# A change to a kernel

A Trainium2 kernel in raw Bass. Each change is traced through the code before it is run; then its result is given, and at the end why.

## The inputs

From the reference program:

~~~python
D_MODEL = 1024
BATCH = 1
SEQ = 1024
DEPTH = 1
DEC_BATCH = 8
DEC_SEQ = 4
PAST_LEN = 512
PAGE_SIZE = 128
NSA_HEADS = 8
NSA_KV_HEADS = 2
NSA_GROUP = NSA_HEADS // NSA_KV_HEADS
NSA_HEAD_DIM = 64
NSA_WIDTH = NSA_HEADS * NSA_HEAD_DIM
NSA_KV_WIDTH = NSA_KV_HEADS * NSA_HEAD_DIM
CMP_BLOCK = 32
CMP_STRIDE = 16
CMP_HIDDEN = 2 * NSA_HEAD_DIM
SEL_BLOCK = 64
SEL_TOPN = 16
WINDOW = 512
GLA_HEADS = 4
GLA_KEY_WIDTH = D_MODEL // 2
GLA_VAL_WIDTH = D_MODEL
GLA_DK = GLA_KEY_WIDTH // GLA_HEADS
GLA_DV = GLA_VAL_WIDTH // GLA_HEADS
GLA_GATE_RANK = 16
GLA_GATE_TAU = 16.0
GLA_CHUNK = 32
Q_BLOCK = 128
NORM_EPS = 1e-6
NEG_INF = -1e30
TINY = 1e-30
FORCE_BONUS = 1e4
IN_SIZES = (NSA_WIDTH, 6 * NSA_KV_WIDTH, 3 * NSA_HEADS, NSA_WIDTH, GLA_KEY_WIDTH, GLA_KEY_WIDTH, GLA_VAL_WIDTH, GLA_GATE_RANK, GLA_VAL_WIDTH, 2 * D_MODEL)
D_IN = NSA_WIDTH * 2 + 6 * NSA_KV_WIDTH + 3 * NSA_HEADS + 2 * GLA_KEY_WIDTH + 2 * GLA_VAL_WIDTH + GLA_GATE_RANK + 2 * D_MODEL
~~~

The reference program's inputs, by name, type and shape:

~~~text
x_prompt: float32 [1, 1024, 1024]
x_sample: float32 [8, 4, 1024]
cache_k_cmp: float32 [1, 40, 128, 2, 64]
cache_v_cmp: float32 [1, 40, 128, 2, 64]
cache_k_slc: float32 [1, 40, 128, 2, 64]
cache_v_slc: float32 [1, 40, 128, 2, 64]
cache_k_win: float32 [1, 8, 512, 2, 64]
cache_v_win: float32 [1, 8, 512, 2, 64]
state_gla: float32 [1, 8, 4, 128, 256]
page_table: int32 [8, 4]
norm_g: float32 [1, 1024]
w_in: float32 [1, 1024, 6952]
phi_k_pe: float32 [1, 32, 64]
phi_k_w1: float32 [1, 2048, 128]
phi_k_w2: float32 [1, 128, 64]
phi_v_pe: float32 [1, 32, 64]
phi_v_w1: float32 [1, 2048, 128]
phi_v_w2: float32 [1, 128, 64]
gla_alpha_up: float32 [1, 16, 512]
gla_alpha_b: float32 [1, 512]
gla_norm_g: float32 [1, 256]
w_branch_a: float32 [1, 512, 1024]
w_branch_b: float32 [1, 1024, 1024]
w_out: float32 [1, 1024, 1024]
final_norm_g: float32 [1024]
~~~

## The kernel

This version passes the check below. Parts that the changes do not touch are left out, as marked.

~~~python
from contextlib import ExitStack
import concourse.bass as bass
from concourse import mybir
F32 = mybir.dt.float32
FR = mybir.dt.float32r
I32 = mybir.dt.int32
ALU = mybir.AluOpType
ACT = mybir.ActivationFunctionType
AX = mybir.AxisListType.X
P = 128
D = 1024
KT = D // P
# ... lines 13 to 17 left out
TOK = SEQ + ST
# ... lines 19 to 36 left out
def hybrid_step(nc, a, outs):
# ... lines 38 to 47 left out
    def sem(name):
        if name not in sem_names:
            sem_names[name] = spare.pop() if spare else ctx.enter_context(
                nc.semaphore(name if stage == 0 else f"{name}_{stage}"))
        return sem_names[name]
# ... lines 53 to 68 left out
    with ctx:
        ps = ctx.enter_context(nc.psum_tensor("ps", [P, 8, 512], F32))
# ... lines 71 to 77 left out
        HH = 7232
# ... lines 79 to 126 left out
        def w_cols(src, c0, n=P):
            return [(slice(0, P), 0, n, src.rearrange("(k p) c -> p k c", p=P)[:, :, c0:c0 + n])]
        def w_pair(c0, r):
            return [(slice(0, P), HD * g, HD, vin[:, :, c0 + 256 * g + HD * r:c0 + 256 * g + HD * r + HD])
# ... lines 131 to 134 left out
        tiles = [Tile("key", j, w_cols(w_in, C_KV + P * c)) for j, c in enumerate((0, 1, 2, 4, 3, 5))]
        NKEY = len(tiles)
        tiles += [Tile("q", r, w_pair(C_Q, r)) for r in range(R)]
        tiles += [Tile("ga", 0, [(slice(0, P), 0, HD, vin[:, :, C_GATE:C_GATE + HD]),
                                 (slice(0, P), HD, RANK, vin[:, :, C_AL:C_AL + RANK])], m=HD + RANK)]
# ... lines 140 to 146 left out
        tiles += [Tile("mb", f, w_cols(w_in, C_MRG + D + P * f)) for f in range(KT)]
        spilled = {(t.kind, t.i): n for n, t in enumerate(tiles[FIRST:])}
# ... lines 149 to 160 left out
        class Ring:
# ... lines 162 to 195 left out
            def products_of(self, kind, c, n, bank, xH, xL, start, stop):
# ... lines 197 to 199 left out
                for k in range(t.kt):
                    mm = nc.tensor.matmul(ps[0:t.m, bank, 0:NF], w[:, c % 2, t.m * k:t.m * k + t.m], x[n][:, k, :],
                                          start=start and k == 0, stop=stop and k == t.kt - 1)
                return mm
            def products(self, c, n, bank, xH, xL, k0=0, k1=KT):
                t = self.tiles[c]
                for k in range(k0, min(k1, t.kt)):
                    for i, (w, x) in enumerate(((self.wH, xH), (self.wH, xL), (self.wL, xH))):
                        mm = nc.tensor.matmul(ps[0:t.m, bank, 0:NF], w[:, c % 2, t.m * k:t.m * k + t.m],
# ... lines 209 to 217 left out
        x_all = at("x_all", [P, TILES, D], REST + 51456)
# ... lines 219 to 221 left out
        junk1 = at("junk1", [P, D], REST + 92416)
        grow1 = at("grow1", [1, D], REST + 101152)
# ... lines 224 to 250 left out
        def bias_rows(dve, link, kv):
# ... lines 252 to 254 left out
            for s in range(16):
# ... lines 256 to 258 left out
                else:
                    ins = nc.vector.scalar_tensor_tensor(out=bsumw[:, :], in0=w1[:, s, :], scalar=col, in1=bsumw[:, :],
                                                         op0=ALU.mult, op1=ALU.add)
# ... lines 262 to 289 left out
        def tiles_by(u):
            c, n, t, bank = unit_of(u)
# ... lines 292 to 300 left out
        def pe_units(pe, count=1):
            for u in units("pe", count):
                c, n, t, bank = unit_of(u)
# ... lines 304 to 309 left out
                ring.products(c, n, bank, hH, hL).then_inc(sem("u_done"), 1)
        def act_units(act, count=1, weights=True):
            for u in units("act", count):
                c, n, t, bank = unit_of(u)
# ... lines 314 to 316 left out
                nc.scalar.activation(stg[:, u % NSTG, :], ps[:, bank, 0:NF], func,
# ... lines 318 to 320 left out
        def dve_units(dve, count=1, weights=True):
            for u in units("dve", count):
                c, n, t, bank = unit_of(u)
                if t.kind in ("za", "zb"):
                    dve.wait_ge(sem("f_act"), u + 1)
                    z, x = stg[:, u % NSTG, :], ps[:, bank, 0:NF]
# ... lines 327 to 334 left out
        def sp_units(sp, count=1):
            for u in units("sp", count):
                c, n, t, bank = unit_of(u)
# ... lines 338 to 344 left out
        nth_turned = {t: n for n, t in enumerate((0, 1, 2, 3, 4, 5, 6, 8, 7), 1)}
# ... lines 346 to 362 left out
                mm.then_inc(sem("xT_done"), 1)
# ... lines 364 to 388 left out
                pe.wait_ge(sem("h_high"), 3)
# ... lines 390 to 403 left out
                pe.wait_ge(sem("h_high"), 6)
# ... lines 405 to 447 left out
        def _(pool):
# ... lines 449 to 476 left out
            for v, name in enumerate(("phi_k_pe", "phi_v_pe")):
# ... lines 478 to 488 left out
        def _(dve):
# ... lines 490 to 503 left out
                dve.wait_ge(sem("h_high"), nth_turned[t])
# ... lines 505 to 529 left out
            for q in range(NPAGES):
                rr = slice(32 * q, 32 * q + 32)
# ... lines 532 to 534 left out
                link(nc.vector.tensor_tensor(idx[rr, :], idx[rr, :], pbase[rr, :].to_broadcast([32, DB]), ALU.add))
# ... lines 536 to 554 left out
        def _(act):
            def squares(i):
                for t in range(*norm_groups[i]):
# ... lines 558 to 561 left out
                    nc.scalar.activation(junk1[0:n, 0:D], x_all[0:n, t, :], ACT.Square,
                                         accum_out=ssq[0:n, t:t + 1]).then_inc(sem("squares"), 1)
            def root(i):
                t0, t1 = norm_groups[i]
                act.wait_ge(sem("squares"), t1)
                nc.scalar.activation(rstd[:, t0:t1], ssq[:, t0:t1], ACT.Sqrt, bias=eps_col, scale=1.0 / D)\
                    .then_inc(sem("sd_ready"), 1)
            def high_of_h(t):
                act.wait_ge(sem("xT_done"), nth_turned[t])
                for x, c, w, off in pieces(t):
                    ins = nc.scalar.activation(hH[x][:, :, c:c + w], xT_of(t)[:, :, off:off + w], ACT.Copy)
                ins.then_inc(sem("h_high"), 1)
# ... lines 574 to 604 left out
            for c in range(FIRST):
# ... lines 606 to 612 left out
                if t.kind == "ga":
# ... lines 614 to 616 left out
                    continue
# ... lines 618 to 632 left out
        def _(sp):
# ... lines 634 to 647 left out
            def store_tokens():
                for j, (pd, sd) in enumerate(((p_kc, s_kc), (p_vc, s_vc), (p_ks, s_ks), (p_kw, s_kw),
# ... lines 650 to 685 left out
        def _(pe):
# ... lines 687 to 698 left out
            def hidden(st):
# ... lines 700 to 707 left out
                for s in range(16):
                    wH, wL = w1H[s // 8][:, s % 8, :], w1L[:, s, :]
                    c0 = ROW * (4 * (s % 2) + s // 2 % 4) + s // 8
                    for i, (w, x) in enumerate(((wH, xH), (wH, xL), (wL, xH))):
# ... lines 712 to 776 left out
        def keys_of(copy, eng, par, kv):
            if kv == 1:
                eng.wait_ge(sem("hid_done"), 1)
            for g in range(G):
                for i, n in enumerate((ROW, ROW - 1)):
# ... lines 782 to 797 left out
        def _(dve):
# ... lines 799 to 822 left out
            def row_tables():
# ... lines 824 to 832 left out
                link(nc.vector.tensor_scalar(hi, hi, -1, 126, ALU.mult, ALU.add))
                link(nc.vector.tensor_scalar(si, hi, 23, None, ALU.logical_shift_left))
                link(nc.vector.tensor_copy(sl_row, zcol[:, 2:3]))
                link(nc.vector.tensor_scalar(zcb, zcb, t_row, sl_row, ALU.add, ALU.mult))
# ... lines 837 to 861 left out
            for g in range(G):
                rows = slice(HD * g, HD * g + HD)
# ... lines 864 to 879 left out
            for g in range(G):
                rows = slice(HD * g, HD * g + NCP)
                c = slice(HD * g, HD * g + HD)
# ... lines 883 to 886 left out
        def _(act):
# ... lines 888 to 903 left out
            def activations(st):
# ... lines 905 to 912 left out
                for src, c0, n in spans:
                    for i, func in enumerate((ACT.Identity, ACT.Sigmoid)):
# ... lines 915 to 1059 left out
        S = at("S", [P, 3, DV], 146112)
# ... lines 1061 to 1073 left out
        mixH = at("mixH", [P, KT, TOK], HH, FR)
        ta_at = [99008] + [140864 + 4 * TOK * f for f in range(4)] + [119872 + 4 * TOK * f for f in range(3)]
        ta = [at(f"ta{f}", [P, TOK], ta_at[f]) for f in range(KT)]
        mixL = [at(f"mixL{f}", [P, TOK], ta_at[f], FR) for f in range(KT)]
# ... lines 1078 to 1082 left out
        woH = [at("woH0", [P, KT, 512], 82112, FR), at("woH1", [P, KT, 512], 44096, FR)]
        woL = [at("woL0", [P, KT, 512], 157920, FR), at("woL1", [P, KT, 512], 60480, FR)]
        xr = at("xr", [P, 3, D], 174816)
        yy = at("yy", [P, 3, D], 187104)
        fg = at("fg", [P, D], 199392)
        jk = at("jk", [P, D], 203488)
        fst = small[:, 136:160]
        mixS = at("mixS", [P, KT, 3 * ST], HH + 33792, FR)
        ysum = at("ysum", [ST, D], 132672)
# ... lines 1092 to 1095 left out
        merges = [Tile("wa", f, [(slice(HD * g, HD * g + HD), 0, P, wba[g, :, :, P * f:P * f + P]) for g in range(G)], kt=R)
# ... lines 1097 to 1106 left out
        pairs = [(6, 7), (0, 1), (2, 3), (4, 5)]
# ... lines 1108 to 1129 left out
        def wo_high(act, j):
            act.wait_ge(wo_sem(j), 16 if j in (5, 6) else 16 * min(j + 1, 6))
            nc.scalar.activation(woH[j // 4][:, :, P * (j % 4):P * (j % 4) + P],
                                 wo_raw(j).rearrange("p (k c) -> p k c", c=P), ACT.Copy).then_inc(sem("wo_high"), 1)
        def wo_low(dve, j):
            dve.wait_ge(sem("wo_high"), j + 1)
            c = slice(P * (j % 4), P * (j % 4) + P)
            nc.vector.tensor_tensor(woL[j // 4][:, :, c], wo_raw(j).rearrange("p (k c) -> p k c", c=P),
                                    woH[j // 4][:, :, c].bitcast(F32), ALU.subtract).then_inc(sem("wo_low"), 1)
# ... lines 1139 to 1175 left out
        def diagonal_products(h, t):
            i, bank, c0 = h % 2, t // 4, P * (t % 4)
            past = (qi[i][:, P * t + CH:P * t + P], Q1[i][:, t, :], Q2[i][:, t, :])
            for x in range(4):
                rows = slice(CH * x, CH * x + CH)
                here = slice(P * t + CH * x, P * t + CH * x + CH)
                if x < 3:
                    nc.tensor.matmul(ps[rows, bank, c0 + CH * (x + 1):c0 + P], ki[i][:, here], past[x],
                                     start=True, stop=True)
            for x in range(4):
                rows = slice(CH * x, CH * x + CH)
                here = slice(P * t + CH * x, P * t + CH * x + CH)
                mm = nc.tensor.matmul(ps[rows, bank, c0 + CH * x:c0 + CH * x + CH], ki[i][:, here], qd[i][:, here],
# ... lines 1189 to 1202 left out
        def turn_v(pe, h, p):
            bank, j = value_bank(h, p), turned_tile(h, p)
# ... lines 1205 to 1214 left out
            for f in range(2):
                if j < 4:
                    for t in range(2 * j, 2 * j + 2):
                        c0 = DV * (t % 2) + P * f
                        mm = nc.tensor.transpose(ps[:, bank, c0:c0 + P], gv_of(h)[:, f, P * t:P * t + P], ident[:, :])
                else:
                    for x in range(4):
                        mm = nc.tensor.matmul(ps[32 * x:32 * x + ST, bank, P * f:P * f + P], gv_of(h)[:, f, SEQ:TOK],
# ... lines 1223 to 1234 left out
        def sums(dve, h):
# ... lines 1236 to 1238 left out
            nc.vector.tensor_tensor_scan(bsum_of(h), resets[min(h, 2)][:, :], zl_of(h)[:, :], 0.0, ALU.mult, ALU.add)\
# ... lines 1240 to 1310 left out
        def turned(act, h, p):
            bank, j = value_bank(h, p), turned_tile(h, p)
# ... lines 1313 to 1315 left out
            if j < 4:
                ins = nc.scalar.activation(vh[h % 2][:, 2 * j:2 * j + 2, :],
                                           ps[:, bank, :].rearrange("p (t c) -> p t c", t=2), ACT.Copy)
            else:
                ins = nc.scalar.activation(vh[h % 2][:, PT, :], ps[:, bank, 0:DV], ACT.Copy)
# ... lines 1321 to 1335 left out
        def load_qk(sp, h):
# ... lines 1337 to 1339 left out
            for j, kind in enumerate(("gq", "gk")):
# ... lines 1341 to 1401 left out
        def _(pe):
# ... lines 1403 to 1437 left out
            def scores(m):
# ... lines 1439 to 1445 left out
                bank = 4 if upper(m) else 0
                for n, c, w, f in cuts[m]:
                    r, i, br = U[n]
                    k0 = first_key(n) + c
                    for g in range(G):
                        rows = slice(HD * g, HD * g + HD)
                        mm = nc.tensor.matmul(ps[:, bank + g, P * f:P * (f + w)], qT[rows, r, P * i:P * i + P],
# ... lines 1453 to 1498 left out
            def z_scores(u):
# ... lines 1500 to 1502 left out
                for b in range(NB):
                    rows = slice(32 * b, 32 * b + 32)
# ... lines 1505 to 1517 left out
            def z_values(u):
                gp, br = ZU[u]
                pe.wait_ge(sem("zPT_copied"), u + 1)
                if br == 2:
                    for b in range(NB):
                        rows = slice(32 * b, 32 * b + 32)
                        mm = nc.tensor.matmul(ps[rows, 3, 0:P], zPTc[0:NCS, gp, rows], vcs[:, NB * gp + b, :],
                                              start=True, stop=True)
                else:
                    n = PU.index(ZU[u])
                    pe.wait_ge(sem(f"vp_loaded{n % 2}"), 16 * NB * (n // 2 + 1))
                    for j in range(5):
                        for b in range(NB):
                            rows = slice(32 * b, 32 * b + 32)
# ... lines 1532 to 1616 left out
        def _(pool):
# ... lines 1618 to 1642 left out
            new = slice(PAST, NK)
            def first_biases():
# ... lines 1645 to 1649 left out
                link(nc.gpsimd.tensor_scalar(zx[:, :], zx[:, :], t_row, None, ALU.add))
                link(nc.gpsimd.tensor_scalar(zb[:, 0, :], zx[:, :], sl_row, None, ALU.mult))
                link(nc.gpsimd.tensor_scalar(zt_new[:, :], zx[:, new], 0.0, BIG, ALU.is_lt, ALU.mult))
                link(nc.gpsimd.tensor_tensor(zb[:, 0, new], zb[:, 0, new], zt_new[:, :], ALU.add))
                for gp in range(2):
                    link(nc.gpsimd.tensor_scalar(zt_new[:, :], bcols, float(-NB * gp), b_row, ALU.add, ALU.is_equal))
                    link(nc.gpsimd.tensor_scalar(zt_new[:, :], zt_new[:, :], -BIG, BIG, ALU.mult, ALU.add))
                    link(nc.gpsimd.tensor_tensor(znew[:, gp, :], zb[:, 0, new], zt_new[:, :], ALU.add))
                link(nc.gpsimd.tensor_scalar(zb[:, 1, :], zx[:, :], float(WIN), BIG, ALU.is_ge, ALU.mult))
                link(nc.gpsimd.tensor_tensor(zb[:, 1, :], zb[:, 1, :], zb[:, 0, :], ALU.add))
# ... lines 1660 to 1697 left out
        def _(dve):
# ... lines 1699 to 1702 left out
            def cmp_score(i):
# ... lines 1704 to 1708 left out
                nc.vector.tensor_tensor(t, ps[:, i % 2, :], cdist[:, i % 2, :], ALU.add).then_inc(sem("cmp_scored"), 1)
# ... lines 1710 to 1716 left out
            def cmp_weights(i):
# ... lines 1718 to 1725 left out
                link(nc.vector.tensor_reduce(l, v8(e), AX, ALU.add))
# ... lines 1727 to 1744 left out
            def score(m):
                for p in range(parts_to[m - 1] if m else 0, parts_to[m]):
# ... lines 1747 to 1759 left out
                    for g in range(G):
# ... lines 1761 to 1763 left out
                        nc.vector.tensor_tensor_reduce(
                            sP[:, g, P * (spot[n] + c):P * (spot[n] + c + w)], ps[:, 4 * upper(m) + g, P * f:P * (f + w)],
                            dist[:, b0:b0 + P * w], slope_of(r, g), 3e38 if c == 0 else low, ALU.add, ALU.min, low)\
# ... lines 1767 to 1784 left out
            def drain(j):
# ... lines 1786 to 1790 left out
                nc.vector.tensor_tensor(o, o, ps[:, 6 + j % 2, :], ALU.add).then_inc(sem("o_added"), 1)
            def decode_queries(r):
                dve.wait_ge(sem("Qb_zero"), 1)
                for g in range(G):
                    rows = slice(HD * g, HD * g + HD)
# ... lines 1796 to 1799 left out
            def z_score(u):
# ... lines 1801 to 1805 left out
                if br == 2:
                    nc.vector.tensor_tensor_reduce(zSc[:, gp, :], ps[:, 3, 0:NCS], zcb, 1.0, 3e38, ALU.add, ALU.min, low)\
# ... lines 1808 to 1810 left out
                link(nc.vector.tensor_tensor_reduce(zS[:, 0:PAST], ps[:, 3, :], zb[:, br, 0:PAST], 1.0, 3e38, ALU.add,
                                                    ALU.min, low))
                nc.vector.tensor_tensor_reduce(zS[:, PAST:NK], zN[:, 2 * gp + br, :], znew[:, gp, :], 1.0, low, ALU.add,
# ... lines 1814 to 1831 left out
            def output(u):
# ... lines 1833 to 1843 left out
                link(nc.vector.scalar_tensor_tensor(out=orow[:, gp, :], in0=ps[:, 3, 0:HD], scalar=w0,
                                                    in1=orow[:, gp, :], op0=ALU.mult, op1=ALU.add))
                nc.vector.scalar_tensor_tensor(out=orow[:, gp, :], in0=ps[:, 3, HD:P], scalar=w1,
                                               in1=orow[:, gp, :], op0=ALU.mult, op1=ALU.add)\
# ... lines 1848 to 1862 left out
            def head_part(t):
# ... lines 1864 to 1877 left out
                elif t == 15:
                    tail_sums(link, 0)
                    link(nc.vector.tensor_reduce(bmt4[:, :, :], own, AX, ALU.add))
                    link(nc.vector.tensor_reduce(bmt[:, :], bmt4[:, :, :], AX, ALU.add))
# ... lines 1882 to 2119 left out
        def _(pe):
            def core(h):
# ... lines 2122 to 2197 left out
                pe.wait_ge(sem("S0_loaded"), 16 * (h + 1))
                pe.wait_ge(sem("go_copied"), ncore * h + PT - 1)
                for q in range(2):
                    for x in range(4):
                        b = 4 * q + x
                        nc.tensor.matmul(ps[32 * x:32 * x + DS, 6, DV * q:DV * q + DV],
                                         qd[i][:, SEQ + DS * b:SEQ + DS * b + DS], state_of(h)[:, b, :],
                                         start=(q == 0), stop=False)
                pe.wait_ge(sem("sA_ready"), h + 1)
                pe.wait_ge(sem("go_copied"), ncore * h + PT)
                for q in range(2):
                    for x in range(4):
                        rows = slice(32 * x, 32 * x + ST)
                        mm = nc.tensor.matmul(ps[:, (3, 4, 5, 7)[x], DV * q:DV * q + DV], Km[rows, q, :], vh[i][rows, PT, :],
                                              start=True, stop=True)
                mm.then_inc(sem("su_done"), 1)
                for q in range(2):
                    for x in range(4):
                        b = 4 * q + x
                        mm = nc.tensor.matmul(ps[32 * x:32 * x + DS, 6, DV * q:DV * q + DV], ATs[:, DS * b:DS * b + DS],
                                              vh[i][0:ST, PT, :], start=False, stop=(q == 1))
                mm.then_inc(sem("go_done"), 1)
            for h in range(GH):
                core(h)
            def turn(p):
                f, j = divmod(p, 3)
                pe.wait_ge(sem("og_normed"), PT * (f // 2) + min(4 * j + 4, PT))
                if j == 2:
                    pe.wait_ge(sem("sample_normed"), f // 2 + 1)
                if p >= 2:
                    pe.wait_ge(sem("og_cut"), p - 1)
                for t in range(4 * j, min(4 * j + 4, TILES)):
                    n = rows_of(t)
                    mm = nc.tensor.transpose(ps[:, 6 + p % 2, P * (t % 4):P * (t % 4) + n],
                                             og[0:n, t, P * f:P * f + P], ident[0:n, 0:n])
                mm.then_inc(sem("ogT_done"), 1)
            def tile(c):
                t = merges[c]
                pe.wait_ge(sem("m_w_low"), c + 1)
                if c >= 2:
                    pe.wait_ge(sem("f_out"), c - 1)
                xH, xL = (thirds(x) for x in ((oH, oL) if t.kind == "wa" else (ogH, ogL)))
                pieces = [3 * f + j for f in turns[c] for j in range(3)] if t.kind == "wa" else []
                for n in range(3):
                    if c == 0 and n == 0:
                        mring.products(0, 0, 0, xH, xL, 0, R - 2)
                        for r in (R - 2, R - 1):
                            pe.wait_ge(sem("o_low"), r + 1)
                            mring.products(0, 0, 0, xH, xL, r, r + 1)
                        continue
                    if c == KT and n == 0:
                        pe.wait_ge(sem("og_low"), KT - 1)
                        mring.products(c, 0, 3 * (c % 2), xH, xL, 0, KT - 1)
                        pe.wait_ge(sem("og_low"), KT)
                        mring.products(c, 0, 3 * (c % 2), xH, xL, KT - 1, KT)
                        continue
                    mm = mring.products(c, n, 3 * (c % 2) + n, xH, xL)
                    if n == 2:
                        mm.then_inc(sem("m_f_done"), 1)
                    for p in pieces[len(pieces) * n // 3:len(pieces) * (n + 1) // 3]:
                        turn(p)
            pe.wait_ge(sem("o_low"), R - 2)
            tile(0)
            pe.wait_ge(sem("go_copied"), ncore * GH)
            pe.wait_ge(sem("sS_ready"), DB * GH)
            for c in range(1, 2 * KT):
                tile(c)
            def out_products(t, half, bank, ks):
                n = rows_of(t)
                for k in ks:
                    tok = slice(P * t, P * t + n)
                    for i, (m, w) in enumerate(((mixH[:, k, tok], woH), (mixH[:, k, tok], woL), (mixL[k][:, tok], woH))):
# ... lines 2270 to 2275 stand in the diff
                        mm = nc.tensor.matmul(ps[0:2 * ST, bank, :], mixS[:, k, ST * i:ST * i + 2 * ST], w[half][:, k, :],
                                              start=(k == 0 and i == 0), stop=(k == KT - 1 and i == 1))
                return mm
            pe.wait_ge(sem("wo_low"), 4)
            pe.wait_ge(sem("mix_low"), KT - 1)
            for t in range(4):
                if t >= 1:
                    pe.wait_ge(sem("f_out"), 2 * KT - 1 + (t == 3))
                out_products(t, 0, pairs[t][0], range(KT - 1))
            pe.wait_ge(sem("mix_low"), KT)
            for t in range(4):
                out_products(t, 0, pairs[t][0], [KT - 1])
            pe.wait_ge(sem("f_out"), 2 * KT)
            pe.wait_ge(sem("wo_low"), KT)
            for t in range(4):
                out_products(t, 1, pairs[t][1], range(KT)).then_inc(sem("y_done"), 1)
            for n, t in enumerate(order):
                if n < 4:
                    continue
                pe.wait_ge(sem("y_added"), n - 3)
                if t == PT:
                    pe.wait_ge(sem("mixS_ready"), KT + 2)
                    for half in range(2):
                        mm = sample_products(half, pairs[n % 4][half])
                    mm.then_inc(sem("y_done"), 1)
                    continue
# ... lines 2302 to 2307 stand in the diff
            def gated(r):
                pool.wait_ge(sem(f"oF_loaded{r}"), 32)
                nc.gpsimd.tensor_tensor(oF[:, r, 0:SEQ], oF[:, r, 0:SEQ], zaF[:, r, 0:SEQ], ALU.mult)\
                    .then_inc(sem("o_gated"), 1)
            def normed(h):
                pool.wait_ge(sem("g_rstd"), 1 if h + 1 < GH else 2)
                for t in range(PT):
                    nc.gpsimd.tensor_scalar(ogv[:, t, h, :], ogv[:, t, h, :], grv[:, t, h:h + 1], None, ALU.mult)\
                        .then_inc(sem("og_normed"), 1)
            pool.wait_ge(sem("S_ready"), PT * (GH - 1))
            pool.dma_start(p_gla[0, 0, GH - 2], S[:, PT % 3, :]).then_inc(sem("pgla_moved"), 16)
            for r in range(R):
                gated(r)
            pool.wait_ge(sem("o_low"), R)
            for h in range(GH):
                normed(h)
            pool.wait_ge(sem("ogT_done"), 3 * KT)
            nc.gpsimd.memset(mixS[:, :, 2 * ST:3 * ST].bitcast(F32), 0.0).then_inc(sem("mixS_ready"), 1)
            for f in range(KT):
                pool.wait_ge(sem("mix_low"), f + 1)
                nc.gpsimd.tensor_copy(mixS[:, f, 0:ST], mixL[f][:, SEQ:TOK].bitcast(F32)).then_inc(sem("mixS_ready"), 1)
        @block.vector
        def _(dve):
            link = linker(dve, "dve_link")
            def masked(h, j):
                dve.wait_ge(sem("at_done"), 2 * h + j + 1)
                if h == 0 and j == 0:
                    dve.wait_ge(sem("av_done"), ncut)
                tt(AT[:, 512 * j:512 * j + 512].rearrange("p (t i) -> p t i", t=4),
                   ps[:, j, :].rearrange("p (t i) -> p t i", t=4),
                   tri[:, :].unsqueeze(1).to_broadcast([P, 4, P]), ALU.mult).then_inc(sem("at_copied"), 1)
            def state(h, t):
                c = PT * h + t
                dve.wait_ge(sem("upd_done"), c + 1)
                dst, u = S[:, (t + 1) % 3, :], ps[:, (4, 5, 2, 3)[t % 4], 0:DV]
                if h == 0 and t == 0:
                    dve.wait_ge(sem("o_spilled"), 16 * (R - 1))
                if t >= 1:
                    dve.wait_ge(sem("go_done"), ncore * h + t - 1)
                    dve.wait_ge(sem("S_ready"), c)
                    if t == 1 and h >= 1:
                        dve.wait_ge(sem("pgla_stored"), 16 * min(h, GH - 2))
                        if h + 1 == GH:
                            dve.wait_ge(sem("pgla_moved"), 16)
                    ins = nc.vector.scalar_tensor_tensor(out=dst, in0=S[:, t % 3, :], scalar=decs[h % 2][:, t, 10:11],
                                                         in1=u, op0=ALU.mult, op1=ALU.add)
                else:
                    ins = nc.vector.tensor_copy(dst, u)
                ins.then_inc(sem("S_ready"), 1)
            def sample(h):
                dve.wait_ge(sem("sA_done"), h + 1)
                link(tt(Km[:, :, :], ps[:, 3, 0:P].unsqueeze(1).to_broadcast([P, 2, P]),
                        bmt[:, :].unsqueeze(2).to_broadcast([P, 2, P]), ALU.mult))
                tt(ATs[:, :], ps[0:ST, 3, 2 * P:2 * P + ST], tris[:, :], ALU.mult).then_inc(sem("sA_ready"), 1)
            def sample_states(h):
                dve.wait_ge(sem("su_done"), h + 1)
                for n in range(DB):
                    b = 4 * (n % 2) + n // 2
                    s = state_of(h)[:, b, :]
                    nc.vector.scalar_tensor_tensor(out=s, in0=s,
                                                   scalar=ebs_of(h)[:, DS * b + DS - 1:DS * b + DS],
                                                   in1=ps[:, (3, 4, 5, 7)[b % 4], DV * (b // 4):DV * (b // 4) + DV],
                                                   op0=ALU.mult, op1=ALU.add).then_inc(sem("sS_ready"), 1)
            def variance(i):
                part = norm_parts[i]
                link(nc.vector.tensor_scalar(part(grv), part(gsv), 1.0 / DV, EPS, ALU.mult, ALU.add))
                dve.sem_inc(sem("g_var"), 1)
            def inverse_sd(i):
                part = norm_parts[i]
                dve.wait_ge(sem("g_sd"), i + 1)
                nc.vector.reciprocal(part(grv), part(gsv)).then_inc(sem("g_rstd"), 1)
            def gate_samples(r):
# ... lines 2380 to 2458 left out
                    sums(dve, h + 2)
                sample_states(h)
            variance_after = [8 * GH + GH - 1, 8 * GH + GH]
            def cut(f):
                staged(dve, "zb", f)
                z = z_of("zb", f)
                for j in range(3):
                    w = min(512, TOK - 512 * j)
                    c = slice(512 * j, 512 * j + w)
                    dve.wait_ge(sem("ogT_done"), 3 * f + j + 1)
                    nc.vector.tensor_tensor(z[:, c], ps[:, 6 + (3 * f + j) % 2, 0:w], z[:, c], ALU.mult)\
                        .then_inc(sem("og_cut"), 1)
            def low_of_og(f):
                dve.wait_ge(sem("og_high"), f + 1)
                nc.vector.tensor_tensor(ogL[:, f, :], z_of("zb", f)[:, :], ogH[:, f, :].bitcast(F32),
                                        ALU.subtract).then_inc(sem("og_low"), 1)
            dve.wait_ge(sem("g_squares"), variance_after[0])
            variance(1)
            for c in range(KT):
                if c == 5:
                    dve.wait_ge(sem("sgla_stored"), 8 * DB * GH)
                for f in turns[c]:
                    cut(f)
                    low_of_og(f)
                staged(dve, "ma", c)
                dve.wait_ge(sem("m_f_done"), c + 1)
                nc.vector.tensor_tensor(split3(ta[c][:, :]), banks(c % 2), split3(z_of("ma", c)[:, :]), ALU.mult)\
                    .then_inc(sem("f_out"), 1)
                if c == 0:
                    inverse_sd(1)
                    dve.wait_ge(sem("g_squares"), variance_after[1])
                    variance(2)
                    inverse_sd(2)
                    dve.wait_ge(sem("og_moved"), 16 * DB * GH)
                    dve.wait_ge(sem("pgla_stored"), 16 * (GH - 1))
                mring.low(dve, c + 2)
            for f in range(KT):
                c = KT + f
                x = z_of("mb", f)[:, :]
                staged(dve, "mb", f)
                dve.wait_ge(sem("m_f_done"), c + 1)
                nc.vector.tensor_tensor(split3(x), banks(c % 2), split3(x), ALU.mult).then_inc(sem("f_out"), 1)
                dve.wait_ge(sem("f_out"), c + 1)
                nc.vector.tensor_tensor(x, x, ta[f][:, :], ALU.add).then_inc(sem("mixed"), 1)
                if f + 2 < KT:
                    mring.low(dve, c + 2)
                if f < 4:
                    wo_low(dve, f)
                dve.wait_ge(sem("mix_high"), f + 1)
                nc.vector.tensor_tensor(mixL[f][:, :], x, mixH[:, f, :].bitcast(F32), ALU.subtract)\
                    .then_inc(sem("mix_low"), 1)
            for j in range(4, KT):
                wo_low(dve, j)
            dve.wait_ge(sem("fg_loaded"), 16)
            def y_add(n):
                m, b = rows_of(order[n]), pairs[n % 4][0]
                dve.wait_ge(sem(f"xr_loaded{n % 3}"), 16 * (n // 3 + 1))
                if n >= 3:
                    dve.wait_ge(sem(f"y_stored{n % 3}"), 16 * (n // 3))
                y, x = yy[0:m, n % 3, :], xr[0:m, n % 3, :]
                if order[n] == PT:
                    dve.wait_ge(sem("y_moved"), 1)
                    link(nc.vector.tensor_tensor(y, ps[0:m, b:b + 2, :].rearrange("p a c -> p (a c)"), x, ALU.add))
                    nc.vector.tensor_tensor(y, y, ysum[:, :], ALU.add).then_inc(sem("y_added"), 1)
                    return
                if n < TILES - 1:
                    dve.wait_ge(sem("y_done"), n + 1)
                    nc.vector.tensor_tensor(y, ps[0:m, b:b + 2, :].rearrange("p a c -> p (a c)"), x, ALU.add)\
                        .then_inc(sem("y_added"), 1)
                    return
                dve.wait_ge(sem("y_half"), 1)
                nc.vector.tensor_tensor(y[:, 0:512], ps[:, b, :], x[:, 0:512], ALU.add).then_inc(sem("y_added"), 1)
# ... lines 2531 to 2538 stand in the diff
                if n < TILES - 1:
# ... lines 2540 to 2548 stand in the diff
                w = D if n < TILES - 1 else 512
                for c in range(0, D, w):
                    y = yy[0:m, n % 3, c:c + w]
                    nc.vector.scalar_tensor_tensor(out=y, in0=y, scalar=r, in1=fg[0:m, c:c + w], op0=ALU.mult,
                                                   op1=ALU.mult).then_inc(sem("y_ready"), 1)
            for n in range(TILES):
                y_add(n)
                y_finish(n)
        @block.scalar
        def _(act):
            squares = 0
            def square(h, t):
                nonlocal squares
                n = rows_of(t)
                if squares >= 1:
                    act.wait_ge(sem("g_squares"), squares)
                nc.scalar.activation(gjunk[0:n, :], og[0:n, t, DV * h:DV * h + DV], ACT.Square,
                                     accum_out=gss[0:n, GH * t + h:GH * t + h + 1]).then_inc(sem("g_squares"), 1)
                squares += 1
            def output(h, t):
                act.wait_ge(sem("go_done"), ncore * h + t + 1)
                nc.scalar.activation(og[:, t, DV * h:DV * h + DV], ps[:, 6 + t % 2, 0:DV], ACT.Copy)\
                    .then_inc(sem("go_copied"), 1)
                if h + 1 < GH:
                    act.wait_ge(sem("go_copied"), ncore * h + t + 1)
                    square(h, t)
            def sd(i):
                part = norm_parts[i]
                act.wait_ge(sem("g_var"), i + 1)
                nc.scalar.activation(part(gsv), part(grv), ACT.Sqrt).then_inc(sem("g_sd"), 1)
            def o_high(r):
                act.wait_ge(sem("o_gated"), r + 1)
                act.wait_ge(sem("oS_gated"), r + 1)
                nc.scalar.activation(oH[:, r, :], oF[:, r, :], ACT.Copy).then_inc(sem("o_high"), 1)
            def sample_output(h):
                act.wait_ge(sem("go_done"), ncore * (h + 1))
                if h == 0:
                    act.wait_ge(sem("o_spilled"), 16 * R)
                nc.scalar.activation(ogs[:, h % 2, :], ps[:, 6, :], ACT.Copy).then_inc(sem("go_copied"), 1)
            def sample_square(h):
                act.wait_ge(sem("og_moved"), 16 * DB * (h + 1))
                square(h, PT)
            for h in range(GH):
                next1, next2 = h + 1 < GH, h + 2 < GH
                if h == 0:
                    turned(act, 0, 0)
                    tail_keys(act, 0, 1)
                    for p in range(1, NV):
                        turned(act, 0, p)
                    exps(act, 1)
                    exp_below(act, 2)
                else:
                    if next1:
                        decays(act, h + 1)
                    tail_keys(act, h, 0)
                    tail_keys(act, h, 1)
                    if next1:
                        inverse_decays(act, h + 1)
                    if h == 1:
                        exp_below(act, 3)
                for t in range(PT):
                    output(h, t)
                    if next1 and t < NV:
                        turned(act, h + 1, t)
                    if next2 and t == 1 + h:
                        log_above(act, h + 2)
                    if not next1 and t == 1:
                        sd(0)
                    if not next1 and t >= 2:
                        if t < 4:
                            o_high(t - 2)
                        elif 5 <= t < 7:
                            o_high(t - 3)
                        elif t == 7:
                            mring.high(act, 0)
                            mring.high(act, 1)
                if h >= 1:
                    sample_square(h - 1)
                if h == 0:
                    last_gates_out(act)
                sample_output(h)
            act.wait_ge(sem("go_copied"), ncore * GH)
            for t in range(PT):
                square(GH - 1, t)
            sd(1)
            sample_square(GH - 1)
            sd(2)
            act.wait_ge(sem("g_rstd"), 3)
            for h in range(GH):
                nc.scalar.activation(ogv[0:ST, PT, h, :], ogv[0:ST, PT, h, :], ACT.Copy,
                                     scale=grv[0:ST, PT, h:h + 1]).then_inc(sem("sample_normed"), 1)
            for c in range(KT):
                for f in turns[c]:
                    act.wait_ge(sem("og_cut"), 3 * f + 3)
                    nc.scalar.activation(ogH[:, f, :], z_of("zb", f)[:, :], ACT.Copy).then_inc(sem("og_high"), 1)
                mring.high(act, c + 2)
            for f in range(KT):
                if f + 2 < KT:
                    mring.high(act, KT + f + 2)
                if f < 4:
                    if f == 0:
                        act.wait_ge(sem("m_f_done"), KT)
                    wo_high(act, f)
                if f == KT - 1:
                    act.wait_ge(sem("m_f_done"), 2 * KT)
                    wo_high(act, 4)
                act.wait_ge(sem("mixed"), f + 1)
                nc.scalar.activation(mixH[:, f, :], z_of("mb", f)[:, :], ACT.Copy).then_inc(sem("mix_high"), 1)
            act.wait_ge(sem("mix_high"), KT)
            act.wait_ge(sem("ogT_done"), 3 * KT)
            nc.scalar.activation(mixS[:, :, ST:2 * ST], mixH[:, :, SEQ:TOK].bitcast(F32), ACT.Copy)\
                .then_inc(sem("mixS_ready"), 1)
            for j in range(5, KT):
                wo_high(act, j)
            squared = 0
            def y_square(src, ss, added):
                nonlocal squared
                act.wait_ge(sem("y_added"), added)
                if squared:
                    act.wait_ge(sem("y_squared"), squared)
                w = src.shape[1]
                nc.scalar.activation(jk[0:src.shape[0], 0:w], src, ACT.Square, accum_out=ss).then_inc(sem("y_squared"), 1)
                squared += 1
            for n, t in enumerate(order):
                if t == PT:
                    b = pairs[n % 4][0]
                    act.wait_ge(sem("y_done"), n + 1)
                    act.wait_ge(sem("m_f_done"), 2 * KT)
                    nc.scalar.activation(ysum[:, :], ps[ST:2 * ST, b:b + 2, :].rearrange("p a c -> p (a c)"), ACT.Copy)\
                        .then_inc(sem("y_moved"), 1)
                m = rows_of(t)
                ss, r = fst[0:m, 2 * n:2 * n + 1], fst[0:m, 2 * n + 1:2 * n + 2]
                if n < TILES - 1:
# ... lines 2682 to 2688 stand in the diff
        def _(sp):
            def load_state(h):
                if 1 <= h < GH - 1:
                    sp.wait_ge(sem("sgla_stored"), 8 * DB * h)
                sp.dma_start(state_of(h)[:, :, :], a["state_gla"][0, :, h].rearrange("b k v -> k b v")).then_inc(sem("S0_loaded"), 16)
            load_state(0)
            for h in range(GH):
                if h + 2 < GH:
                    load_qk(sp, h + 2)
                    load_v(sp, h + 2)
                if h == 0:
                    sp.wait_ge(sem("orow_spilled"), 32)
                    for b in range(DB):
                        for g in range(G):
                            sp.dma_start(oN[DS * b:DS * b + DS, :].rearrange("t (r g d) -> t g r d", r=R, g=G)[:, g],
                                         orow_spill[b, R * g:R * g + R].rearrange("r t d -> t r d"))\
                                .then_inc(sem("oN_loaded"), 16)
                if h + 2 == GH:
                    sp.wait_ge(sem("raw_read"), GH)
                    for r in range(R):
                        sp.dma_start(zaF[:, r, :], spill_of("za", r)).then_inc(sem(f"oF_loaded{r}"), 16)
                        if r == 0:
                            sp.wait_ge(sem("elem_done"), GH)
                        sp.dma_start(oF[:, r, 0:SEQ], o_spill[:, r, :]).then_inc(sem(f"oF_loaded{r}"), 16)
                else:
                    sp.wait_ge(sem("S_ready"), PT * (h + 1))
                    sp.dma_start(p_gla[0, 0, h], S[:, PT % 3, :]).then_inc(sem("pgla_stored"), 16)
                if h + 1 == GH:
                    sp.wait_ge(sem("su_done"), GH)
                    mring.load(sp, 2)
                    sp.wait_ge(sem("go_done"), ncore * GH)
                    load_item(sp, 1)
                    load_item(sp, 2)
                sp.wait_ge(sem("go_copied"), ncore * (h + 1))
                for b in range(DB):
                    sp.dma_start(og[DS * b:DS * b + DS, PT, DV * h:DV * h + DV],
                                 ogs[32 * (b % 4):32 * (b % 4) + DS, h % 2, DV * (b // 4):DV * (b // 4) + DV])\
                        .then_inc(sem("og_moved"), 16)
                if h + 2 == GH:
                    sp.wait_ge(sem("su_done"), h + 1)
                    load_state(h + 1)
                    mring.load(sp, 0)
                for b in range(DB // 2):
                    sp.wait_ge(sem("sS_ready"), DB * h + 2 * b + 2)
                    sp.dma_start(s_gla[0, b:DB:4, h].rearrange("b k v -> k b v"),
                                 state_of(h)[:, b:DB:4, :])\
                        .then_inc(sem("sgla_stored"), 16)
                if h + 2 < GH:
                    load_state(h + 1)
                if h + 2 == GH:
                    mring.load(sp, 1)
                    load_item(sp, 0)
            loads = 3
            def load_to(c):
                nonlocal loads
                while loads < c:
                    mring.load(sp, loads)
                    loads += 1
            for i in range(3, len(items)):
                kind, f = items[i]
                if kind != "mb" and items[i - 1][0] == "ma":
                    load_to(items[i - 1][1] + 3)
                load_item(sp, i)
                if kind == "ma":
                    load_to(f + 3)
                elif kind == "mb":
                    if f == 0:
                        sp.wait_ge(sem("og_low"), KT)
                    if f < 5:
                        if f >= 1:
                            sp.wait_ge(sem("wo_low"), f)
# ... lines 2760 to 2774 left out
            sp.dma_start(fg[:, :], a["final_norm_g"].unsqueeze(0).to_broadcast([P, D])).then_inc(sem("fg_loaded"), 16)
            for n, t in enumerate(order):
                if n + 3 < TILES:
                    sp.wait_ge(sem("y_added"), n + 1)
# ... lines 2779 to 2781 left out
                w = D if n < TILES - 1 else 512
                for c in range(0, D, w):
                    if c:
                        sp.wait_ge(sem("y_ready"), n + 2)
                    sp.dma_start(dst[:, c:c + w], yy[0:rows_of(t), n % 3, c:c + w]).then_inc(sem(f"y_stored{n % 3}"), 16)
            for s, count in enumerate((3, 3, 4)):
# ... lines 2788 to 2797 left out
_OUTS = ([(1, SEQ, D), (DB, DS, D)] + [(1, 1, SEQ, G, HD)] * 4 + [(1, 1, WIN, G, HD)] * 2 + [(1, 1, GH, DK, DV)]
         + [(1, DB, DS, G, HD)] * 4 + [(1, DB, WIN, G, HD)] * 2 + [(1, DB, GH, DK, DV)])
def kernel(**inputs):
# ... lines 2801 to 2810 left out
    outs = [nc.dram_tensor(f"out_{i}", shape, F32, kind="ExternalOutput").ap() for i, shape in enumerate(_OUTS)]
# ... lines 2812 to 2814 left out
~~~

## The check

Each version is built for the chip and then run in the instruction-level simulator with its race detector on. The run must end, and the outputs must be finite and agree with the reference within bounds. A version can fail by a data race, a semaphore race, a deadlock, NaN or inf, wrong values, a read of memory that it has not written, or a refusal by the build. The simulator fills memory that was never written with NaN and refuses most reads of bytes that still belong to an earlier tile.

## Change 1, to the kernel above

~~~diff
--- before.py
+++ after.py
@@ -2270,6 +2270,14 @@
                         mm = nc.tensor.matmul(ps[0:n, bank, :], m, w[half][:, k, :],
                                               start=(k == 0 and i == 0), stop=(k == KT - 1 and i == 2))
                 return mm
+            def last_products(t, bank):
+                tok = slice(P * t, P * t + P)
+                for c in (0, 256):
+                    for k in range(KT):
+                        for i, (m, w) in enumerate(((mixH[:, k, tok], woH), (mixH[:, k, tok], woL), (mixL[k][:, tok], woH))):
+                            mm = nc.tensor.matmul(ps[:, bank, c:c + 256], m, w[1][:, k, c:c + 256],
+                                                  start=(k == 0 and i == 0), stop=(k == KT - 1 and i == 2))
+                    mm.then_inc(sem("y_done"), 1)
             def sample_products(half, bank):
                 for k in range(KT):
                     for i, w in enumerate((woH, woL)):
@@ -2302,6 +2310,8 @@
                 mm = out_products(t, 0, pairs[n % 4][0], range(KT))
                 if n == TILES - 1:
                     mm.then_inc(sem("y_half"), 1)
+                    last_products(t, pairs[n % 4][1])
+                    continue
                 out_products(t, 1, pairs[n % 4][1], range(KT)).then_inc(sem("y_done"), 1)
         @block.gpsimd
         def _(pool):
@@ -2531,8 +2541,14 @@
                 dve.wait_ge(sem("y_squared"), n + 1)
                 nc.vector.tensor_scalar(fst[:, 20:21], fst[:, 19:20], 1.0 / D, EPS, ALU.mult, ALU.add)\
                     .then_inc(sem("half_var"), 1)
-                dve.wait_ge(sem("y_done"), n + 1)
-                nc.vector.tensor_tensor(y[:, 512:D], ps[:, b + 1, :], x[:, 512:D], ALU.add).then_inc(sem("y_added"), 1)
+                for j, c in enumerate((512, 768)):
+                    dve.wait_ge(sem("y_done"), n + 1 + j)
+                    nc.vector.tensor_tensor(y[:, c:c + 256], ps[:, b + 1, c - 512:c - 256], x[:, c:c + 256], ALU.add)\
+                        .then_inc(sem("y_added"), 1)
+                    if j == 0:
+                        dve.wait_ge(sem("y_squared"), n + 2)
+                        nc.vector.scalar_tensor_tensor(out=fst[:, 21:22], in0=fst[:, 22:23], scalar=1.0 / D, in1=fst[:, 20:21],
+                                                       op0=ALU.mult, op1=ALU.add).then_inc(sem("half_var"), 1)
             def y_finish(n):
                 m = rows_of(order[n])
                 ss, r = fst[0:m, 2 * n:2 * n + 1], fst[0:m, 2 * n + 1:2 * n + 2]
@@ -2540,9 +2556,9 @@
                     dve.wait_ge(sem("y_squared"), n + 1)
                     nc.vector.tensor_scalar(r, ss, 1.0 / D, EPS, ALU.mult, ALU.add).then_inc(sem("y_var"), 1)
                 else:
-                    dve.wait_ge(sem("y_squared"), n + 2)
-                    dve.wait_ge(sem("half_var"), 1)
-                    nc.vector.scalar_tensor_tensor(out=r, in0=ss, scalar=1.0 / D, in1=fst[:, 20:21], op0=ALU.mult,
+                    dve.wait_ge(sem("y_squared"), n + 3)
+                    dve.wait_ge(sem("half_var"), 2)
+                    nc.vector.scalar_tensor_tensor(out=r, in0=ss, scalar=1.0 / D, in1=fst[:, 21:22], op0=ALU.mult,
                                                    op1=ALU.add).then_inc(sem("y_var"), 1)
                 dve.wait_ge(sem("y_sd"), n + 1)
                 link(nc.vector.reciprocal(r, ss))
@@ -2682,7 +2698,8 @@
                     y_square(yy[0:m, n % 3, :], ss, n + 1)
                 else:
                     y_square(yy[:, n % 3, 0:512], fst[:, 19:20], n + 1)
-                    y_square(yy[:, n % 3, 512:D], ss, n + 2)
+                    y_square(yy[:, n % 3, 512:768], fst[:, 22:23], n + 2)
+                    y_square(yy[:, n % 3, 768:D], ss, n + 3)
                 act.wait_ge(sem("y_var"), n + 1)
                 nc.scalar.activation(ss, r, ACT.Sqrt).then_inc(sem("y_sd"), 1)
         @block.sync
~~~

### Trace

1. The diff, hunk by hunk.
 - PE, new `last_products(t, bank)`: two column groups, c = 0 and 256, of one PSUM bank. Each has KT × 3 matmuls into `ps[:, bank, c:c + 256]`, and `y_done` rises after each group.
 - PE, order loop: at n == TILES - 1 the call `last_products(t, pairs[n % 4][1])` and `continue` replace the 512-wide `out_products`.
 - DVE, `y_add` tail: two 256-wide adds from `ps[:, b + 1, ...]`, waiting `y_done` n+1 and n+2. Between them a `scalar_tensor_tensor` combines fst columns 20 and 22 into 21 and increments `half_var`.
 - DVE, `y_finish`: waits become `y_squared` n+3 and `half_var` 2, and in1 becomes fst column 21.
 - ACT: the second square is split into 512:768 (to column 22, `y_added` n+2) and 768:D (to `ss`, n+3).

2. Numbers. D = 1024 gives KT = 8. SEQ = 1024 makes eight full tiles plus the sample tile PT; TILES is defined in a part left out. The loop `n < 4` and `nth_turned` over 0..8 agree with TILES = 9. The last trip is n = 8, `pairs[0] = (6, 7)`, so b = 6 and the second half is in bank 7. The last tile uses full-partition slices, as the passing code already did with `ps[:, b, :]`.

3. Does `y_done` still count correctly? Trips n = 0..3 give 4, n = 4..7 give 4 more (the PT branch increments once too), so 8 precede the last tile. The two groups raise it to 9 and 10. DVE waits n+1+j = 9, then 10. Only the PE increments it, and each group's last matmul carries the increment. Counts agree.

4. `y_added`: 8 before the last tile, 9 after columns 0:512, 10 after 512:768, 11 after 768:1024. ACT waits 9, 10, 11. `y_squared` follows as 9, 10, 11: DVE waits 9 for column 19, 10 for column 22 and 11 for `ss`. `half_var` goes 1, 2 and the wait is 2. SP's printed wait on `y_added`, n+1 with n+3 < TILES, reaches 6 at most and is unaffected.

5. Could the new waits form a cycle? PE waits for nothing inside `last_products`, so 9 and 10 always arrive. DVE adds 512:768, then waits for `y_squared` 10. ACT can reach that after `y_squared` 9 and `y_added` 10, both already issued. DVE then adds 768:D, ACT squares it to 11, DVE writes r, and `y_var` lets ACT take the root. The chain terminates.

6. Column use. fst has 24 columns. For n = 8, `ss` is column 16 and r is 17, so columns 19, 20, 21 and 22 are outside every (2n, 2n+1) pair up to 17. Column 22 is written by ACT's accumulator before `y_squared` 10; column 21 by DVE before `half_var` 2. There is no unwritten read. The arithmetic is sum1/D + EPS, plus sum2/D, plus sum3/D: the same variance.

7. Is column 20 ready when the new `scalar_tensor_tensor` reads it? No wait for `half_var` 1 stands before it; the old reader had one. The write is followed on DVE by the 512:768 add, whose `y_added` 10 releases ACT's square, whose `y_squared` 10 DVE awaits. There is an intervening Vector op plus a cross-engine round trip. The Trainium skill's VectorE page reports that one intervening DVE op removed the stale read in its measurement, and its PSUM page says that ACT/DVE queues are strict FIFO. Whether the detector accepts this indirect chain is not shown, so this remains a secondary doubt.

8. Accumulation flags. The second group's k = 0, i = 0 has start=True in bank 7, which clears the written bits of the whole bank while columns 0:256 hold finished sums. The Trainium skill's PSUM page says only bits are cleared, not data. Group one has issued all 24 of its matmuls and is never accumulated into again; matmuls complete in program order. The data survives, so values are not damaged by the flag.

9. Was bank 7 free at the start? For n = 8 PE waits `y_added` ≥ n-3 = 5, so tile n = 4, the previous user of pair (6, 7), has been added. ACT's possible `ysum` read of a PT pair is followed by `y_moved` and then that tile's `y_added`. Entry into bank 7 is ordered.

10. What does PE do while DVE reads columns 0:256? `mm.then_inc(sem("y_done"), 1)` at c = 0 raises it to 9. PE has no wait before the c = 256 group and starts at once, writing `ps[:, 7, 256:512]` with 24 matmuls over all 128 partitions. DVE, released by 9, runs `nc.vector.tensor_tensor(y[:, c:c + 256], ps[:, b + 1, c - 512:c - 256], ...)`, which reads `ps[:, 7, 0:256]` over all four quadrants. The columns are disjoint, but bank and partitions are the same.

11. Does anything separate the two? `y_done` 10 guards only the second add; no semaphore makes PE wait for the first. The PSUM page states that a TensorE write and a VectorE read of one bank × quadrant at the same time collide, disjoint columns included, and that the guard must be by bank. A 512-column fp32 row is exactly 2 KiB, so both halves share bank 7. The earlier half step was different: `y_half` releases a read of bank 6 while PE writes bank 7.

12. Could timing hide it? DVE may still be finishing the bank 6 work and waiting for `y_squared` 9 when `y_done` reaches 9. Yet nothing orders the read after the second group, so the pair is unordered on every schedule. Printed code elsewhere respects the bank rule: PE waits `sA_ready` before writing bank 3 again, and `y_moved` separates ACT's and DVE's reads of one pair.

13. Remaining operands. Matmul moving width 256 of FR slices, DVE with one PSUM input and one SBUF input, and a [P, 1] in1 with immediate scalar are forms the passing code already resembles; partition starts are 0. Nothing there points to a build refusal.

14. Weighing. Counts, columns, flags and values close. The DVE read of bank 7, columns 0:256, against PE's unguarded writes to bank 7, columns 256:512, does not close and is the fault met first. The forecast is a data race in the form of a PSUM bank conflict, with doubt only over whether the detector judges by bank or by bytes.

Verdict before the run: it fails with a data race (chance of passing: 14 in 100).

### Result

The version failed with a data race.

~~~text
PsumBankConflict: PSUM bank conflict (core 0): DVE READ(ps) and the earlier PE WRITE(ps) both use PSUM bank 7, partitions 0-31, and nothing orders them: the earlier instruction is PE instruction #7886 and engine DVE is only synchronized with PE instructions through #7867.
Prior Instruction I-14128 :  PE Matmult out=[dt.float32@ps_set+3840:[[4096, 128], [1, 256]]] in=[dt.float32r@woH1_3341_set+3328:[[4096, 128], [1, 256]], dt.float32r@mixH_3316_set+7232:[[8448, 128], [1, 128]]] start_tensor_calc=False stop_tensor_calc=False tile_size=(128, 128) tile_position=(0, 0) 
Current Instruction I-14825 : DVE TensorTensor wait:S[h_high]>=9 out=[dt.float32@yy_3345_set+2560:[[3072, 128], [1, 256]]] in=[dt.float32@ps_set+3584:[[4096, 128], [1, 256]], dt.float32@xr_3344_set+2560:[[3072, 128], [1, 256]]] op=AluOpType.add  update:S[xT_done]++1
~~~

## Trying a fix

Steps 10 and 11 found this fault. PE's write starts at ps+3840, bank 7 column 256; DVE's read starts at ps+3584, bank 7 column 0. DVE is synchronized only through #7867, before write #7886. The second group needs another free bank.

~~~diff
--- before.py
+++ after.py
@@ -2271,7 +2271,9 @@
                                               start=(k == 0 and i == 0), stop=(k == KT - 1 and i == 2))
                 return mm
-            def last_products(t, bank):
+            def last_products(t, n):
                 tok = slice(P * t, P * t + P)
-                for c in (0, 256):
+                for c, bank in ((0, pairs[n % 4][1]), (256, pairs[(n + 1) % 4][0])):
+                    if c:
+                        pe.wait_ge(sem("y_added"), n - 2)
                     for k in range(KT):
                         for i, (m, w) in enumerate(((mixH[:, k, tok], woH), (mixH[:, k, tok], woL), (mixL[k][:, tok], woH))):
@@ -2311,5 +2313,5 @@
                 if n == TILES - 1:
                     mm.then_inc(sem("y_half"), 1)
-                    last_products(t, pairs[n % 4][1])
+                    last_products(t, n)
                     continue
                 out_products(t, 1, pairs[n % 4][1], range(KT)).then_inc(sem("y_done"), 1)
@@ -2542,10 +2544,11 @@
                 nc.vector.tensor_scalar(fst[:, 20:21], fst[:, 19:20], 1.0 / D, EPS, ALU.mult, ALU.add)\
                     .then_inc(sem("half_var"), 1)
-                for j, c in enumerate((512, 768)):
+                for j, (c, bank) in enumerate(((512, b + 1), (768, pairs[(n + 1) % 4][0]))):
                     dve.wait_ge(sem("y_done"), n + 1 + j)
-                    nc.vector.tensor_tensor(y[:, c:c + 256], ps[:, b + 1, c - 512:c - 256], x[:, c:c + 256], ALU.add)\
+                    nc.vector.tensor_tensor(y[:, c:c + 256], ps[:, bank, c - 512:c - 256], x[:, c:c + 256], ALU.add)\
                         .then_inc(sem("y_added"), 1)
                     if j == 0:
                         dve.wait_ge(sem("y_squared"), n + 2)
+                        dve.wait_ge(sem("half_var"), 1)
                         nc.vector.scalar_tensor_tensor(out=fst[:, 21:22], in0=fst[:, 22:23], scalar=1.0 / D, in1=fst[:, 20:21],
                                                        op0=ALU.mult, op1=ALU.add).then_inc(sem("half_var"), 1)
~~~

Group two now writes bank 0 while DVE reads bank 7. Bank 0 last served n = 5, whose add raises y_added to 6, the count PE awaits; that add needs only earlier PE work, so no cycle forms. The half_var wait restores direct order for column 20. All increment totals stay unchanged. The remaining risk is a left-out line that uses bank 0 or fst columns 21 and 22. Chance of passing: 90 in 100.

The patched version passed the check.

The run confirms that the patch gives a version the check accepts; it was not run on a chip. The patch cures the fault, and the early read may still overlap the second group, now in another bank. It gives up a free start: group two now waits for tile n = 5's add. "that add needs only earlier PE work" is false: `y_add(5)` also waits for `xr_loaded2` and `y_stored2`, and follows `y_finish(4)`, which needs ACT.

## Why change 1 failed

The deciding rule is the Trainium skill's, on its PSUM page: different engines must be kept apart by bank and quadrant, not by address. Before the change, `y_half` released a read of the pair's first bank while PE wrote the second, and `y_done` rose only after the last write to that second bank.

A chip would be harmed if the accesses overlap: the PSUM page measured `PSUM_COLLISION` and wrong data for such pairs, disjoint columns included. This kernel's chip behaviour is not run.

The trace in hindsight. The forecast was right, and steps 10 and 11 decided it. The message settles the doubt left in step 14: the detector judges by bank and partitions, since the two column ranges are disjoint. Step 7's doubt, fst column 20 read without a direct `half_var` wait, is not answered by these two runs: the failing run stopped at an add before that read, and the patched version puts the wait in. Step 2 took TILES from a left-out line, inferring 9; bank 7 in the message agrees.

To carry over. When one PSUM bank's result is split so that a reader starts on the first columns early, check whether TensorE is still writing other columns of that bank and quadrant; disjoint columns do not separate the engines.
